# A change to a kernel

A Trainium2 kernel in Tile for eight cores. Each change is traced through the code before it is run; then its result is given, and at the end why.

## The inputs

From the reference program:

~~~python
D_MODEL = 1024
BATCH = 1
SEQ = 1024
DEPTH = 1
HEAD_DIM = 64
FOX_HEADS = 8
DIL_GROUPS = ((128, 1), (512, 4), (2048, 16))
DIL_HEADS_PER_GROUP = 4
N_DIL_GROUPS = len(DIL_GROUPS)
DIL_HEADS = N_DIL_GROUPS * DIL_HEADS_PER_GROUP
QK_HEADS = FOX_HEADS + DIL_HEADS
FOX_WIDTH = FOX_HEADS * HEAD_DIM
DIL_WIDTH = DIL_HEADS * HEAD_DIM
DIL_OUT_WIDTH = DIL_HEADS_PER_GROUP * HEAD_DIM
Q_BLOCK = 128
NUM_BUCKETS = 32
REL_MAX_DISTANCE = 2048
N_GROUPS = 4
EXPERTS_PER_GROUP = 8
N_EXPERTS = N_GROUPS * EXPERTS_PER_GROUP
TOP_K_IN_GROUP = 2
EXPERT_HIDDEN = D_MODEL // 2
MOE_BLOCK = 128
EPS = 1e-6
OFF_FOX_Q = 0
OFF_FOX_K = OFF_FOX_Q + FOX_WIDTH
OFF_FOX_V = OFF_FOX_K + FOX_WIDTH
OFF_FOX_F = OFF_FOX_V + FOX_WIDTH
OFF_DIL_Q = OFF_FOX_F + FOX_HEADS
OFF_DIL_K = OFF_DIL_Q + DIL_WIDTH
OFF_DIL_V = OFF_DIL_K + DIL_WIDTH
OFF_GATE_A = OFF_DIL_V + DIL_WIDTH
OFF_GATE_B = OFF_GATE_A + D_MODEL
N_IN = OFF_GATE_B + D_MODEL
kernel_name = 'hybrid_fox_dilated_hmoe_adaln'
def setup_float32(seed: int = 0) -> dict:
    key = jax.random.key(0)
    ks = jax.random.split(key, 21)
    def nrm(k, shape, scale):
        return jax.random.normal(k, shape, jnp.float32) * scale
    return {
        'x': nrm(ks[0], (BATCH, SEQ, D_MODEL), 1.0),
        'c': nrm(ks[1], (BATCH, D_MODEL), 1.0),
        'rel_bias_table': nrm(ks[2], (NUM_BUCKETS, DIL_HEADS), 0.5),
        'w_ada': nrm(ks[3], (DEPTH, D_MODEL, 6 * D_MODEL), D_MODEL ** -0.5),
        'b_ada': nrm(ks[4], (DEPTH, 6 * D_MODEL), 0.02),
        'norm1_g': 1.0 + nrm(ks[5], (DEPTH, D_MODEL), 0.02),
        'w_in': nrm(ks[6], (DEPTH, D_MODEL, N_IN), D_MODEL ** -0.5),
        'b_forget': 3.0 + nrm(ks[7], (DEPTH, FOX_HEADS), 0.1),
        'q_gain': 1.0 + nrm(ks[8], (DEPTH, QK_HEADS, HEAD_DIM), 0.02),
        'k_gain': 1.0 + nrm(ks[9], (DEPTH, QK_HEADS, HEAD_DIM), 0.02),
        'w_branch_a': nrm(ks[10], (DEPTH, FOX_WIDTH, D_MODEL), FOX_WIDTH ** -0.5),
        'w_branch_b': nrm(ks[11], (DEPTH, DIL_OUT_WIDTH, D_MODEL), DIL_OUT_WIDTH ** -0.5),
        'w_out': nrm(ks[12], (DEPTH, D_MODEL, D_MODEL), D_MODEL ** -0.5),
        'norm2_g': 1.0 + nrm(ks[13], (DEPTH, D_MODEL), 0.02),
        'w_router_group': nrm(ks[14], (DEPTH, D_MODEL, N_GROUPS), D_MODEL ** -0.5),
        'b_router_group': nrm(ks[15], (DEPTH, N_GROUPS), 0.01),
        'w_router_expert': nrm(ks[16], (DEPTH, D_MODEL, N_EXPERTS), D_MODEL ** -0.5),
        'b_router_expert': nrm(ks[17], (DEPTH, N_EXPERTS), 0.01),
        'w1': nrm(ks[18], (DEPTH, N_EXPERTS, D_MODEL, EXPERT_HIDDEN), D_MODEL ** -0.5),
        'w3': nrm(ks[19], (DEPTH, N_EXPERTS, D_MODEL, EXPERT_HIDDEN), D_MODEL ** -0.5),
        'w2': nrm(ks[20], (DEPTH, N_EXPERTS, EXPERT_HIDDEN, D_MODEL), EXPERT_HIDDEN ** -0.5),
    }
def setup_float32(seed=0):
    import zlib
    import numpy as np
    out = dict(_drawn_inputs(seed))
    spreads = {}
    factors = {'norm1_g': 3.046,
     'q_gain': 5.198,
     'k_gain': 4.619,
     'b_router_group': 62.49,
     'b_router_expert': 16.047,
     'norm2_g': 4.147}
    for name, (base, spread) in spreads.items():
        noise = np.random.default_rng([zlib.crc32(name.encode()), seed]).standard_normal(out[name].shape)
        drawn = base * np.exp(spread * noise) if base else spread * noise
        out[name] = __import__('jax').numpy.asarray(drawn.astype(out[name].dtype))
    for name, factor in factors.items():
        out[name] = (out[name] * factor).astype(out[name].dtype)
    return out
def setup_inputs():
    return {k: jnp.asarray(v).astype(jnp.bfloat16) for k, v in setup_float32(0).items()}
~~~

## The kernel

This version passes the check below. Parts that the changes do not touch are left out, as marked.

~~~python
import numpy as np
import concourse.bass as bass
import concourse.tile as tile
from concourse import mybir
F32 = mybir.dt.float32
F16 = mybir.dt.float16
BF = mybir.dt.bfloat16
ACT = mybir.ActivationFunctionType
ALU = mybir.AluOpType
AX = mybir.AxisListType
ALL8 = [list(range(8))]
NEG = -1.0e30
# ... lines 13 to 25 left out
def _bucket(dist):
    nb, md = 32, 2048
    me = nb // 2
    d = np.maximum(dist, 1).astype(np.float32)
    large = me + (np.log(d / me) / np.log(md / me) * (nb - me)).astype(np.int32)
    large = np.minimum(large, nb - 1)
    return np.where(dist < me, dist, large).astype(np.int32)
def _onehot(m, dil, ok):
    out = np.zeros((33, len(m)), np.float32)
    b = _bucket(np.clip(m, 0, None) * dil)
# ... lines 36 to 41 left out
def _consts():
    c = {}
    eye = np.eye(128, dtype=np.float32)
    q = np.arange(128)[:, None]
    k = np.arange(128)[None, :]
    c["eye"] = eye
    c["cmask"] = np.where(k <= q, 0.0, NEG)
    c["tri"] = (q <= k).astype(np.float32)
    c["stri"] = (q < k).astype(np.float32)
    c["ones"] = np.ones((128, 128), np.float32)
    pm0 = np.zeros((128, 128), np.float32)
    pm1 = np.zeros((128, 128), np.float32)
# ... lines 54 to 58 left out
    z = np.arange(640)
    m = 383 - z
    c["oh0"] = _onehot(m, 1, (m >= 0) & (m <= 128))
    z = np.arange(320)
# ... lines 63 to 65 left out
    c["oh2"] = _onehot(np.where(ok, m // 4, 0), 16, ok)
    c["oh"] = np.concatenate([c["oh0"], c["oh1"], c["oh2"]], 1)
    c["packb"] = np.concatenate([c[n] for n in ("cmask", "tri", "stri", "pm0", "pm1")], 1)
    c["iota"] = np.tile(np.arange(1024, dtype=np.float32)[None, :], (128, 1))
    tok = (np.arange(8)[None, :] * 128 + np.arange(128)[:, None]).astype(np.float32)
    c["tokid"] = tok
    return c
def kernel(tc: tile.TileContext, ins: dict, outs: list) -> None:
    nc = tc.nc
    out = outs[0]
    C = _consts()
# ... lines 77 to 79 left out
    V, S, G, T, D = nc.vector, nc.scalar, nc.gpsimd, nc.tensor, nc.sync
    x = ins["x"][0]
    w_in = ins["w_in"][0].rearrange("(k p) n -> p k n", p=128)
    from contextlib import ExitStack
    es = ExitStack()
    with es:
        cp = es.enter_context(tc.sbuf_pool(name="consts", bufs=1))
        bp_ = es.enter_context(tc.sbuf_pool(name="big", bufs=1))
        ap = cp
        def big(name, shape, dt, off, bufs=1, tag=None):
            kw = {"tag": tag} if tag else {}
            return bp_.tile(shape, dt, name=name, offset=int(off * 1024), bufs=bufs, **kw)
        dp = es.enter_context(tc.tile_pool(name="dram", bufs=1, space=bass.MemoryType.DRAM))
        def const(name, dt, eng=None):
            arr = C[name]
            t = cp.tile(list(arr.shape), dt, name="c_" + name)
            h = nc.inline_tensor(arr.astype(mybir.dt.np(dt)) if hasattr(mybir.dt, "np") else arr, name="k_" + name)
            (eng or G).dma_start(out=t[:], in_=h[:, :])
            return t
# ... lines 99 to 110 stand in the diff
        V.tensor_copy(eyef[:], eyeb[:])
        onesb = cp.tile([128, 128], BF, name="onesb")
        V.memset(onesb[:], 1.0)
        bada = cp.tile([48, 128], BF, name="bada")
        S.dma_start(out=bada[:], in_=ins["b_ada"][0].rearrange("(a p) -> a p", p=128))
        ngl = cp.tile([16, 128], BF, name="ngl")
        S.dma_start(out=ngl[0:8, :], in_=ins["norm1_g"][0].rearrange("(a p) -> a p", p=128))
        S.dma_start(out=ngl[8:16, :], in_=ins["norm2_g"][0].rearrange("(a p) -> a p", p=128))
        epst = cp.tile([128, 2], F32, name="epst")
# ... lines 120 to 126 left out
        for n, o, w in groups:
            wt[n] = big("w_" + n, [128, 8, w], BF, off)
            off += w * 16 / 1024
        wg = [big("wg%d" % i, [128, 8, 512], BF, 60.125 + 8 * i) for i in range(4)]
        def after(t, dep):
            D.dma_start(out=t.bitcast(F16), in_=dep)
        def load_w(i, dep=None):
# ... lines 134 to 137 left out
                g_ = i - len(groups)
                t, o, w = wg[g_], OFF_GA + 512 * g_, 512
            if dep is not None:
# ... lines 141 to 149 stand in the diff
        V.memset(tab[32:33, :], 1.0)
# ... lines 151 to 158 stand in the diff
        ps_cm = tc.psum_pool(name="ps1", bufs=1)
        pp = ps_cm.__enter__()
        ptx = pp.tile([128, 8, 128], BF, name="ptx", tag="tr", bufs=2)
        for k in range(8):
            T.transpose(ptx[:, k, :], xs[:, 128 * k:128 * k + 128], eyeb[:])
# ... lines 164 to 167 left out
        pss = pp.tile([128, 512], F32, name="pss", tag="pj", bufs=2)
        for k in range(8):
            T.matmul(pss[:, 0:128], onesb[:], sq[:, k, :], start=(k == 0), stop=(k == 7))
        rstd = cp.tile([128, 128], F32, name="rstd")
        def mk_rstd(dst, src):
            S.activation(dst, src, ACT.Sqrt, bias=epst[:, 0:1], scale=1.0 / 1024)
            V.reciprocal(dst, dst)
        mk_rstd(rstd[:], pss[:, 0:128])
        xn = big("xn", [128, 8, 128], F32, 121.125)
        V.tensor_tensor(xn[:], xT[:], rstd[:].unsqueeze(1).to_broadcast([128, 8, 128]), ALU.mult)
        cf = cp.tile([128, 8], F32, name="cf")
        th = cp.tile([128, 8], F32, name="cth")
        S.activation(th[:], csb[:], ACT.Exp, scale=-1.0)
        V.tensor_scalar(th[:], th[:], 1.0, 0.0, ALU.add, ALU.add)
        V.reciprocal(th[:], th[:])
        V.tensor_tensor(cf[:], th[:], csb[:], ALU.mult)
        chl = cp.tile([128, 8, 2], F16, name="chl")
        V.tensor_copy(chl[:, :, 0], cf[:])
        V.tensor_tensor(chl[:, :, 1], cf[:], chl[:, :, 0], ALU.subtract)
        pm = pp.tile([128, 512], F32, name="pmod", tag="pj", bufs=2)
# ... lines 188 to 191 left out
        mymod = cp.tile([128, 6], F32, name="mymod")
        pmc = cp.tile([128, 12], F32, name="pmc")
        V.tensor_copy(pmc[:], pm[:, 0:12])
        pmv = pmc[:].rearrange("p (j t) -> p j t", t=2)
        V.tensor_tensor(mymod[:], pmv[:, :, 0], pmv[:, :, 1], ALU.add)
        dep16 = cp.tile([1, 2], F16, name="dep16")
        V.tensor_copy(dep16[:, 0:1], mymod[0:1, 0:1])
        load_w(1, dep16[:, 0:1])
        allmod = cp.tile([128, 8, 6], F32, name="allmod")
        with tc.collective(replica_groups=ALL8, shared_outs=[allmod[:]], sems=1) as cc:
            inc = cc.remote_dma_broadcast_einops(allmod[:], mymod[:], remote_sem=cc.sems[0], repeat="R p f -> S p R f")
            cc.wait_inc(cc.sems[0], inc, acquire=[allmod[:]])
        pt0 = pp.tile([128, 8, 128], BF, name="ptb", tag="tr", bufs=2)
        T.transpose(pt0[:, 0, 0:48], bada[:], eyeb[0:48, 0:48])
        T.transpose(pt0[:, 1, 0:16], ngl[:], eyeb[0:16, 0:16])
        modT = cp.tile([128, 48], F32, name="modT")
        V.tensor_copy(dep16[:, 1:2], allmod[0:1, 7, 0:1])
        load_w(2, dep16[:, 1:2])
        load_w(3, dep16[:, 1:2])
        load_w(4, dep16[:, 1:2])
        gT = cp.tile([128, 16], F32, name="gT")
        V.tensor_copy(gT[:], pt0[:, 1, 0:16])
        V.tensor_tensor(modT[:], allmod[:].rearrange("p r f -> p (r f)"), pt0[:, 0, 0:48], ALU.add)
        a1 = cp.tile([128, 8], F32, name="a1")
        a2 = cp.tile([128, 8], F32, name="a2")
        V.scalar_tensor_tensor(a1[:], modT[:, 8:16], 1.0, gT[:, 0:8], ALU.add, ALU.mult)
        V.scalar_tensor_tensor(a2[:], modT[:, 32:40], 1.0, gT[:, 8:16], ALU.add, ALU.mult)
        b1, b2 = modT[:, 0:8], modT[:, 24:32]
# ... lines 220 to 225 stand in the diff
        V.tensor_copy(ghl[:, 0], gp[:])
        V.tensor_tensor(ghl[:, 1], gp[:], ghl[:, 0], ALU.subtract)
        for a in range(0, 1280, 512):
            b = min(1280, a + 512)
            p = pp.tile([128, 512], F32, name="pgain", tag="S", bufs=3)
# ... lines 231 to 235 left out
        def modulate(xn, a, b, hh, hl):
            for k in range(8):
                S.activation(hh[:, k, :], xn[:, k, :], ACT.Identity, bias=b[:, k:k + 1], scale=a[:, k:k + 1])
                V.tensor_scalar(xn[:, k, :], xn[:, k, :], a[:, k:k + 1], b[:, k:k + 1], ALU.mult, ALU.add)
# ... lines 240 to 242 left out
        FA, FD = 514, 896
        sendA = big("sendA", [128, 8, FA], F16, 132.25)
        sendD = big("sendD", [128, 8, FD], F16, 140.5)
        sDv = sendD[:].rearrange("p (j q) f -> p j q f", q=2)
        def proj(n, w):
            p = pp.tile([128, 512], F32, name="pj_" + n, tag="S", bufs=3)
# ... lines 249 to 253 left out
        def rms(pv, nh, gain_off, hlt, dup):
# ... lines 255 to 257 left out
            V.tensor_reduce(ss[:, 0:nh], sq_[:, 0:nh, :], AX.X, ALU.add)
# ... lines 259 to 261 left out
            if gain_off is None:
                V.tensor_tensor(qn[:, 0:nh, :], pv, ss[:, 0:nh].unsqueeze(2).to_broadcast([128, nh, 64]), ALU.mult)
            else:
                for h in range(nh):
                    V.scalar_tensor_tensor(qn[:, h, :], pv[:, h, :], ss[:, h:h + 1],
                                           gains[:, gain_off + 64 * h:gain_off + 64 * h + 64], ALU.mult, ALU.mult)
            S.activation(hlt[:, 0:nh, 0:64], qn[:, 0:nh, :], ACT.Copy)
            G.tensor_tensor(hlt[:, 0:nh, 64:128], qn[:, 0:nh, :], hlt[:, 0:nh, 0:64], ALU.subtract)
            if dup:
                G.tensor_copy(hlt[:, 0:nh, 128:192], hlt[:, 0:nh, 0:64])
        def trans(hlt, nh, off):
            p = pp.tile([128, 8, 128], F16, name="tr", tag="tr", bufs=2)
            for h in range(nh):
                T.transpose(p[:, h, :], hlt[:, h, off:off + 128], eyeh[:])
# ... lines 276 to 286 stand in the diff
        rms(p[:].rearrange("p (h e) -> p h e", e=64), 8, None, t, False)
        load_w(6, t[0:1, 0, 0:1])
        V.tensor_copy(sendA[:, :, 256:384], trans(t, 8, 0)[:])
        p = proj("fv", 512)
        pv = p[:].rearrange("p (h e) -> p h e", e=64)
        S.copy(sendA[:, :, 384:448], pv)
        load_w(7, sendA[0:1, 0, 384:385])
        V.tensor_tensor(sendA[:, :, 448:512], pv, sendA[:, :, 384:448], ALU.subtract)
# ... lines 295 to 297 left out
        V.tensor_tensor(z[:], p[:, 0:8], bfg[:], ALU.add)
        V.tensor_scalar(za[:], z[:], -1.0, 0.0, ALU.mult, ALU.add)
        V.tensor_tensor(za[:], za[:], z[:], ALU.min)
        S.activation(za[:], za[:], ACT.Exp)
        S.activation(za[:], za[:], ACT.Ln, bias=1.0)
# ... lines 303 to 308 stand in the diff
            for a in range(0, nv, 512):
                b = min(nv, a + 512)
                p = pp.tile([128, 512], F32, name="pbias", tag="pj", bufs=2)
                T.matmul(p[0:1, 0:b - a], tab[:, g:g + 1], oh[:, o0 + a:o0 + b], start=True, stop=True)
                V.tensor_copy(vec[:, a:b], p[0:1, 0:b - a])
            dv = dp.tile([1, 640], BF, name="dvec%d" % g)
            G.dma_start(out=dv[:, 0:nv], in_=vec[:, 0:nv])
            if g == 0:
                bt = cp.tile([128, w], BF, name="bt%d" % g)
                dv2 = dp.tile([1, 640], BF, name="dvec_s")
                G.dma_start(out=dv2[:, 0:638], in_=dv[:, bass.ds(1 - par, 638)])
                base = dv2[:, 0:1]
                src = bass.AP(base.tensor, base.offset, [[2, 128], [1, 384]])
                G.dma_start(out=bt[:], in_=src)
            else:
                base = dv[:, 0:1]
                src = bass.AP(base.tensor, base.offset, [[1, 64], [1, 256]])
                if g == 1:
                    bt12 = cp.tile([128, 2, 256], BF, name="bt12")
                G.dma_start(out=bt12[0:64, g - 1], in_=src)
                G.dma_start(out=bt12[64:128, g - 1], in_=src)
            bias.append(bt)
        rA = big("rA", [128, 8, FA], F16, 154.5)
        rD = big("rD", [128, 8, FD], F16, 162.75)
        with tc.collective(replica_groups=ALL8, shared_outs=[rA[:]], sems=1) as cc:
            inc = cc.remote_dma_broadcast_einops(rA[:], sendA[:], remote_sem=cc.sems[0], rearrange="R p S f -> S p R f")
            cc.wait_inc(cc.sems[0], inc, acquire=[rA[:]])
# ... lines 336 to 342 left out
        def cp_eng(o, i):
            cnt[0] += 1
            if cnt[0] % 2:
                V.tensor_copy(o, i)
            else:
                S.copy(o, i)
        def par_evac(tr, h0, off):
            for q in range(2):
                src = tr[:, h0:h0 + 4, :].rearrange("c j (i s q) -> c j q s i", q=2, s=2)[:, :, q]
                cp_eng(sDv[:, :, q, off:off + 64].rearrange("c j (s i) -> c j s i", s=2), src)
        def unit(kind, g, pv4):
            if kind == "q":
# ... lines 355 to 357 left out
                p_ = pp.tile([128, 8, 128], F16, name="tr", tag="tr", bufs=2)
# ... lines 359 to 363 left out
            elif kind == "k":
# ... lines 365 to 368 left out
                tr = trans(t, 4, 0)
                if g == 0:
                    for q in range(2):
                        cp_eng(sDv[:, :, q, K0[0]:K0[0] + 128], tr[:, 0:4, :])
                else:
                    par_evac(tr, 0, K0[g])
            else:
# ... lines 376 to 380 left out
                else:
                    t = new_hl()
                    S.copy(t[:, 0:4, 0:64], pv4)
# ... lines 384 to 393 stand in the diff
                V.tensor_tensor(lfp[:, b, :], lfp[:, b - 1, :], lfv[:, b - 1, :], ALU.add)
            lfs = ap.tile([128, 8], F32, name="lfs")
            V.tensor_tensor(lfs[:], lfp[:, :, 0], lfp[:, :, 1], ALU.add)
# ... lines 397 to 399 left out
            pc = pp.tile([128, 512], F32, name="pcum", tag="pj", bufs=2)
# ... lines 401 to 407 left out
            cr = ap.tile([8, 3, 128], F16, name="cr")
            V.tensor_scalar(cs[:], pc[0:8, 0:128], -1.0, 0.0, ALU.mult, ALU.add)
            for i in range(3):
                V.tensor_copy(cr[:, i, :], cs[:])
# ... lines 412 to 418 stand in the diff
            if gi == 3:
                fox_cum()
# ... lines 421 to 423 left out
        with tc.collective(replica_groups=ALL8, shared_outs=[rD[:]], sems=1) as cc:
            inc = cc.remote_dma_broadcast_einops(rD[:], sendD[:], remote_sem=cc.sems[0], rearrange="R p S f -> S p R f")
            cc.wait_inc(cc.sems[0], inc, acquire=[rD[:]])
        wa2 = big("wa2", [128, 8, 1024], BF, 0)
        wav = ins["w_branch_a"][0].rearrange("(h p) n -> p h n", p=64)
        wb2 = big("wb2", [128, 4, 1024], BF, 16)
        wbv = ins["w_branch_b"][0].rearrange("(h p) n -> p h n", p=64)
        wo = big("wo", [128, 8, 1024], BF, 24.125)
        def load_branch(dep, dep2):
            for t, v in ((wa2, wav), (wb2, wbv)):
                after(t[0:1, 0, 0:1], dep)
                D.dma_start(out=t[0:64], in_=v)
                after(t[64:65, 0, 0:1], dep2)
                D.dma_start(out=t[64:128], in_=v)
        load_branch(rD[0:1, 0, 0:1], rD[64:65, 0, 0:1])
        def load_wo(dep):
            after(wo[0:1, 0, 0:1], dep)
            D.dma_start(out=wo[:], in_=ins["w_out"][0].rearrange("(k p) n -> p k n", p=128))
        wr = cp.tile([128, 8, 36], BF, name="wr")
        D.dma_start(out=wr[:, :, 0:4], in_=ins["w_router_group"][0].rearrange("(k p) n -> p k n", p=128))
        D.dma_start(out=wr[:, :, 4:36], in_=ins["w_router_expert"][0].rearrange("(k p) n -> p k n", p=128))
# ... lines 445 to 451 stand in the diff
            t3 = big("w3_%d" % e, [128, 8, 512], BF, pieces[3 * e + 1])
            t2 = big("w2_%d" % e, [128, 4, 1024], BF, pieces[3 * e + 2])
            ew.append((t1, t3, t2))
        def load_piece(e, i, dep=None):
            if dep is not None:
                after(ew[e][i][0:1, 0, 0:1], dep)
            src = ins[("w1", "w3", "w2")[i]][0, e].rearrange("(k p) n -> p k n", p=128)
            D.dma_start(out=ew[e][i][:], in_=src)
# ... lines 460 to 467 stand in the diff
                V.tensor_reduce(nm[:, i:i + 1], sp, AX.X, ALU.max)
            if len(ranges) > 1:
                V.tensor_scalar(nm[:, 2:3], nm[:, 0:1], nm[:, 1:2], -1.0, ALU.max, ALU.mult)
            else:
                V.tensor_scalar(nm[:, 2:3], nm[:, 0:1], -1.0, 0.0, ALU.mult, ALU.add)
# ... lines 473 to 475 left out
            if len(ranges) > 1:
                V.tensor_tensor(l[:, 0:1], l[:, 0:1], l[:, 1:2], ALU.add)
            V.reciprocal(l[:, 3:4], l[:, 0:1])
            return l[:, 3:4]
        def finish(po, rl, q0):
            o = at.tile([128, 128], F32, name="o32", tag="o32", bufs=2)
            yhl = at.tile([128, 128], F16, name="yhl", tag="yhl", bufs=2)
            V.tensor_scalar(o[:, 0:64], po[:, 0:64], rl, 0.0, ALU.mult, ALU.add)
            V.scalar_tensor_tensor(o[:, 64:128], po[:, 64:128], rl, o[:, 0:64], ALU.mult, ALU.add)
            V.tensor_copy(yhl[:, 0:64], o[:, 64:128])
            V.tensor_tensor(yhl[:, 64:128], o[:, 64:128], yhl[:, 0:64], ALU.subtract)
            pt = pp.tile([128, 8, 128], F16, name="ptr", tag="tr", bufs=2)
            T.transpose(pt[:, 0, :], yhl[:], eyeh[:])
            return pt
        def transposes(P, cols, PT):
            pt = pp.tile([128, 8, 128], F16, name="ptr", tag="tr", bufs=2)
            for i, (lo, n) in enumerate(cols):
                T.transpose(pt[0:n, i, :], P[:, lo:lo + n], eyeh[:])
            full = [i for i, (lo, n) in enumerate(cols) if n == 128]
            nf = len(full)
            cp_eng(PT[:, 0:nf, :], pt[:, 0:nf, :])
            for i, (lo, n) in enumerate(cols):
                if n != 128:
                    cp_eng(PT[0:n, i, :], pt[0:n, i, :])
        tg = big("tg", [128, 2, 8, 128], F32, 176.75)
        gn = [0]
        def gate_work(n):
            for _ in range(n):
# ... lines 504 to 507 left out
                p = pp.tile([128, 256], F32, name="pg", tag="pg", bufs=1)
                for c2 in range(2):
                    c4 = 2 * (u % 2) + c2
                    for h in (hh, hl):
                        for k in range(8):
                            T.matmul(p[:, 128 * c2:128 * c2 + 128], wg[u // 2][:, k, 128 * c4:128 * c4 + 128], h[:, k, :],
                                     start=(h is hh and k == 0), stop=(h is hl and k == 7))
                c0 = 2 * (u % 4)
                S.activation(tg[:, u // 4, c0:c0 + 2, :], p[:].rearrange("p (c t) -> p c t", t=128), ACT.Tanh, scale=0.5)
        def fox_a(b):
            n = 128 * (b + 1)
            rngs = []
            for h0 in range(0, b + 1, 4):
                h1 = min(b + 1, h0 + 4)
# ... lines 522 to 532 stand in the diff
        def fox_b(b, st):
            P, rl = st
            PT = big("PT", [128, 8, 128], F16, 136.25, bufs=2, tag="PT")
            transposes(P, [(128 * c, 128) for c in range(b + 1)], PT)
            po = pp.tile([128, 512], F32, name="po", tag="pj", bufs=2)
            for c in range(b + 1):
# ... lines 539 to 546 stand in the diff
        vg = []
        qord = big("qord", [128, 6, 4, 128], F16, 142.25)
        def dil_prep():
            for g in (1, 2):
                vsrc = big("vsrc%d" % g, [128, 2, 256], F16, 149.25 + g)
                for s in range(2):
                    cp_eng(vsrc[:, s, :].rearrange("p (b i) -> p b i", i=32), rD[:, :, V0[g] + 32 * s:V0[g] + 32 * s + 32])
                vt = big("vg%d" % g, [128, 2, 2, 128], F16, 147.25 + 1 * g)
                pt = pp.tile([128, 8, 128], F16, name="ptr", tag="tr", bufs=2)
                for s in range(2):
                    for c in range(2):
                        T.transpose(pt[:, 2 * s + c, :], vsrc[:, s, 128 * c:128 * c + 128], eyeh[:])
                cp_eng(vt[:].rearrange("p s c e -> p (s c) e"), pt[:, 0:4, :])
                vg.append(vt)
            for g in range(3):
                for v, off in enumerate((Q0[g], QS[g])):
                    for s in range(2):
                        cp_eng(qord[:, 2 * g + v, :, 64 * s:64 * s + 64].rearrange("p b (c i) -> p b c i", i=32),
                               rD[:, :, off + 32 * s:off + 32 * s + 32].rearrange("p (b c) i -> p b c i", c=2))
        def dil_a(b):
            Sa = pp.tile([128, 512], F32, name="S", tag="S", bufs=3)
            Sb = pp.tile([128, 512], F32, name="S", tag="S", bufs=3)
# ... lines 569 to 587 left out
        def dil_b(b, st):
# ... lines 589 to 593 left out
            for g in (1, 2):
                base = 512 + (g - 1) * wg_
                for c in range((wg_ + 127) // 128):
                    n = min(128, wg_ - 128 * c)
                    if n == 128:
                        gparts[g].append((len(cols), n, c))
                        cols.append((base + 128 * c, n))
                    else:
                        short.append((g, base + 128 * c, n, c))
            for g, lo, n, c in short:
                gparts[g].append((len(cols), n, c))
                cols.append((lo, n))
            transposes(P, cols, PT)
            po = pp.tile([128, 512], F32, name="po", tag="pj", bufs=2)
            for g in (1, 2):
                for idx, n, c in gparts[g]:
                    for s in range(2):
                        T.matmul(po[64 * s:64 * s + 64, 0:128], PT[0:n, idx, 64 * s:64 * s + 64], vg[g - 1][0:n, s, c, :],
                                 start=(g == 1 and c == 0), stop=False, skip_group_check=True)
# ... lines 613 to 619 stand in the diff
        b2b = big("b2b", [128, 1024], F16, 126.125)
        g2b = big("g2b", [128, 1024], F16, 116.125)
        wrs = cp.tile([128, 2, 8, 36], F16, name="wrs")
        rcst = cp.tile([128, 36], F32, name="rcst")
        vecs = cp.tile([128, 32], F32, name="vecs")
        rows = big("rows", [32, 2, 128], F16, 128.125)
        def rows_prep():
            for i, v in enumerate((g1h[:], a2[:], b2, modT[:, 40:48])):
                G.tensor_copy(vecs[:, 8 * i:8 * i + 8], v)
            p = pp.tile([128, 512], F32, name="prow", tag="pj", bufs=2)
            T.transpose(p[0:32, 0:128], vecs[:], eyef[:])
            V.tensor_copy(rows[:, 0], p[0:32, 0:128])
            V.tensor_tensor(rows[:, 1], p[0:32, 0:128], rows[:, 0], ALU.subtract)
        def bcast(i, d2):
            dst = (g1b, a2b, b2b, g2b)[i]
# ... lines 635 to 643 stand in the diff
            wbs = big("wbs", [128, 2, 8, 36], F16, 130.5)
            for vec, dst in ((a2[:], wrs), (b2, wbs)):
                G.tensor_tensor(wtmp[:], wr[:], vec.unsqueeze(2).to_broadcast([128, 8, 36]), ALU.mult)
                G.tensor_copy(dst[:, 0], wtmp[:])
                G.tensor_tensor(dst[:, 1], wtmp[:], dst[:, 0], ALU.subtract)
            prc = pp.tile([128, 512], F32, name="prc", tag="pj", bufs=2)
            T.matmul(prc[:, 0:36], onesb[0:1, :], br[:], start=True, stop=False)
            for w_ in range(2):
# ... lines 652 to 706 stand in the diff
            lv = ml[:, 4 * c2:4 * c2 + 4, :].rearrange("p c t -> p (c t)")
            S.copy(hv, ta[:])
            V.tensor_tensor(lv, ta[:], hv, ALU.subtract)
        for i in range(9, 11):
            load_piece(i // 3, i % 3, mh[0:1, 0, 0:1])
# ... lines 712 to 715 left out
        xhT = big("xhT", [128, 8, 128], F16, 152.25)
        xlT = big("xlT", [128, 8, 128], F16, 154.25)
        u = big("u", [128, 1024], F32, 158.25)
# ... lines 719 to 725 stand in the diff
            V.tensor_tensor(xm[:, c0], p[:], g1b[:, c0], ALU.mult)
            V.tensor_tensor(xm[:, c0], xm[:, c0], xs[:, c0], ALU.add)
            S.copy(xh[:, c0], xm[:, c0])
            junk = big("junk", [128, 512], BF, 136.25, bufs=2, tag="junk")
            S.activation(junk[:], xm[:, c0], ACT.Square, accum_out=st[:, d2:d2 + 1])
# ... lines 731 to 737 stand in the diff
        V.tensor_tensor(st[:, 2:3], st[:, 0:1], st[:, 1:2], ALU.add)
        mk_rstd(st[:, 3:4], st[:, 2:3])
        rs2 = st[:, 3:4]
        h2t = big("h2t", [128, 1024], F16, 156.25)
# ... lines 742 to 753 stand in the diff
                T.matmul(pr[:, 0:36], m[:, k, :], wrs[:, w_, k, :], start=(n_ == 0), stop=(n_ == 23))
                n_ += 1
        lg = mg.tile([128, 36], F32, name="lg")
        V.scalar_tensor_tensor(lg[:], pr[:, 0:36], rs2, rcst[:], ALU.mult, ALU.add)
        sm = mg.tile([128, 16], F32, name="sm")
        V.tensor_reduce(sm[:, 0:1], lg[:, 0:4], AX.X, ALU.max)
        V.tensor_scalar(sm[:, 1:2], sm[:, 0:1], -1.0, 0.0, ALU.mult, ALU.add)
# ... lines 761 to 763 left out
        V.tensor_scalar(gm[:], lg[:, 0:4], sm[:, 0:1], -NEG, ALU.is_lt, ALU.mult)
# ... lines 765 to 770 left out
        V.tensor_scalar(sm[:, 3:4], t8[:, 0:1], -1.0, 0.0, ALU.mult, ALU.add)
        S.activation(sm[:, 4:5], t8[:, 1:2], ACT.Exp, bias=sm[:, 3:4])
        V.scalar_tensor_tensor(sm[:, 5:6], sm[:, 4:5], 1.0, sm[:, 2:3], ALU.add, ALU.mult)
# ... lines 774 to 777 left out
        V.tensor_scalar(W[:], elf, t8[:, 1:2], sm[:, 6:7], ALU.is_ge, ALU.mult)
        V.tensor_tensor(W[:], W[:], ee[:], ALU.mult)
        We = mg.tile([128, 8, 4], F32, name="We")
        with tc.collective(replica_groups=ALL8, shared_outs=[We[:]], sems=1) as cc:
# ... lines 782 to 794 stand in the diff
        V.tensor_scalar(posm[:], sel[:].rearrange("p b e -> p (b e)"), -4096.0, 4096.0, ALU.mult, ALU.add)
        V.tensor_tensor(posm[:], ppos[:, 0:32], posm[:], ALU.add)
        iw = mg.tile([128, 8, 4, 2], F16, name="iw")
        V.tensor_copy(iw[:, :, :, 0], tokid[:].unsqueeze(2).to_broadcast([128, 8, 4]))
        V.tensor_copy(iw[:, :, :, 1], We[:])
        ps_cm.__exit__(None, None, None)
        ps_cm = tc.psum_pool(name="ps4", bufs=1)
        pp = ps_cm.__enter__()
        Sel = big("Sel", [128, 8, 4, 128], F16, 132.25)
        for b in range(8):
            for e in range(4):
                V.tensor_scalar(Sel[:, b, e, :], iota[:, 0:128], posm[:, 4 * b + e:4 * b + e + 1], 0.0, ALU.is_equal, ALU.add)
        pidx = pp.tile([128, 512], F32, name="pidx", tag="m", bufs=4)
# ... lines 808 to 813 left out
        for e in range(4):
            V.tensor_scalar(SelW[:, e, :], iota[:], idw[:, 2 * e:2 * e + 1], idw[:, 2 * e + 1:2 * e + 2], ALU.is_equal, ALU.mult)
        xsel = big("xsel", [128, 8, 512], F16, 148.25)
        for k in range(8):
            p = pp.tile([128, 512], F32, name="pxs", tag="m", bufs=4)
            for b in range(8):
                T.matmul(p[:], h2a[:, b, 128 * k:128 * k + 128], Sel[:, b].rearrange("p e s -> p (e s)"), start=(b == 0), stop=(b == 7))
            cp_eng(xsel[:, k, :], p[:])
        ye = big("ye", [128, 4, 1024], BF, 162.75)
        acs = []
        for e in range(4):
            t1, t3, t2 = ew[e]
            p1 = pp.tile([128, 512], F32, name="p1", tag="m", bufs=4)
            p3 = pp.tile([128, 512], F32, name="p3", tag="m", bufs=4)
            for p_, tw in ((p1, t1), (p3, t3)):
# ... lines 829 to 834 left out
            V.scalar_tensor_tensor(th_[:], th_[:], 1.0, p1[:], ALU.add, ALU.mult)
            ac = big("ac", [128, 4, 128], BF, 140.25, bufs=4, tag="ac")
            V.scalar_tensor_tensor(ac[:].rearrange("p c t -> p (c t)"), th_[:], 0.5, p3[:], ALU.mult, ALU.mult)
# ... lines 838 to 844 stand in the diff
            p = pp.tile([128, 512], F32, name="pf", tag="m2", bufs=4)
            for r in range(8):
                T.matmul(p[:, 0:CW], eyeb[:], rps[d][:, r, :], start=(r == 0), stop=(r == 7))
            V.tensor_tensor(ob[:], p[:, 0:CW], xmt[:, CW * d:CW * d + CW], ALU.add)
            fin = big("fin%d" % d, [128, 8, CW], BF, offs["fin"][d])
            with tc.collective(replica_groups=ALL8, shared_outs=[fin[:]], sems=1) as cc:
                inc = cc.remote_dma_broadcast_einops(fin[:], ob[:], remote_sem=cc.sems[0], repeat="R p f -> S p R f")
                cc.wait_inc(cc.sems[0], inc, acquire=[fin[:]])
            D.dma_start(out=out[0].rearrange("(r p) d -> p r d", p=128)[:, :, CW * d:CW * d + CW], in_=fin[:])
        for d in range(ND):
            for e in range(4):
                p = pp.tile([128, 512], F32, name="py", tag="m2", bufs=4)
                for hc in range(4):
                    T.matmul(p[:, 0:CW], acs[e][:, hc, :], ew[e][2][:, hc, CW * d:CW * d + CW], start=(hc == 0), stop=(hc == 3))
                V.tensor_tensor(ye[:, e, CW * d:CW * d + CW], p[:, 0:CW], g2b[:, CW * d:CW * d + CW], ALU.mult)
            part = big("part%d" % d, [128, 8, CW], BF, offs["part"][d])
            for b in range(8):
                p = pp.tile([128, 512], F32, name="pc", tag="m2", bufs=4)
                for e in range(4):
                    T.matmul(p[:, 0:CW], SelW[:, e, 128 * b:128 * b + 128], ye[:, e, CW * d:CW * d + CW], start=(e == 0), stop=(e == 3))
                cp_eng(part[:, b, :], p[:, 0:CW])
            rp = big("rp%d" % d, [128, 8, CW], BF, offs["rp"][d])
            rps.append(rp)
            with tc.collective(replica_groups=ALL8, shared_outs=[rp[:]], sems=1) as cc:
                inc = cc.remote_dma_broadcast_einops(rp[:], part[:], remote_sem=cc.sems[0], rearrange="R p S f -> S p R f")
                cc.wait_inc(cc.sems[0], inc, acquire=[rp[:]])
# ... lines 871 to 873 left out
        ps_cm.__exit__(None, None, None)
~~~

## The check

Each version is built for the chip and then run in the instruction-level simulator with its race detector on. The run must end, and the outputs must be finite and agree with the reference within bounds. A version can fail by a data race, a semaphore race, a deadlock, NaN or inf, wrong values, a read of memory that it has not written, or a refusal by the build. The simulator fills memory that was never written with NaN and refuses most reads of bytes that still belong to an earlier tile. Tile gives a tile its slot at its first write; tiles of one tag take their slots in the order in which the code first writes them, while other ready work may be reordered; a deadlock over slots is found when the kernel is built.

## Change 1, to the kernel above

~~~diff
--- before.py
+++ after.py
@@ -99,12 +99,12 @@
         eyeb = const("eye", BF, S)
         csb = cp.tile([128, 8], BF, name="csb")
         D.dma_start(out=csb[:], in_=ins["c"][0].rearrange("(p k) -> p k", k=8))
-        xs = big("xs", [128, 1024], BF, 188.75)
-        D.dma_start(out=xs[:], in_=x)
         wada = big("wada", [128, 8, 768], BF, 92.125)
         wv = ins["w_ada"][0].rearrange("(p k) n -> p k n", k=8)
         D.dma_start(out=wada[:, 0:4, :], in_=wv[:, 0:4, :])
         S.dma_start(out=wada[:, 4:8, :], in_=wv[:, 4:8, :])
+        xs = big("xs", [128, 1024], BF, 188.75)
+        D.dma_start(out=xs[:], in_=x)
         eyeh = cp.tile([128, 128], F16, name="eyeh")
         V.tensor_copy(eyeh[:], eyeb[:])
         eyef = cp.tile([128, 128], F32, name="eyef")
@@ -141,9 +141,6 @@
                 after(t[0:1, 0, 0:1], dep)
             D.dma_start(out=t[:], in_=w_in[:, :, o:o + w])
         load_w(0)
-        grow = big("grow", [1, 2, 1280], BF, 104.125)
-        G.dma_start(out=grow[:, 0], in_=ins["q_gain"][0:1].rearrange("o h e -> o (h e)"))
-        G.dma_start(out=grow[:, 1], in_=ins["k_gain"][0:1].rearrange("o h e -> o (h e)"))
         bfg = cp.tile([128, 8], BF, name="bfg")
         G.dma_start(out=bfg[:], in_=ins["b_forget"][0:1, :].to_broadcast([128, 8]))
         tab = cp.tile([33, 3], BF, name="tab")
@@ -151,8 +148,6 @@
         rel = ins["rel_bias_table"].rearrange("b (g h) -> b g h", h=4)
         with nc.allow_non_contiguous_dma(reason="tiny table"):
             G.dma_start(out=tab[0:32, :].unsqueeze(2), in_=rel[:, :, bass.ds(jj, 1)])
-        oh = big("c_oh", [33, 1280], BF, 162.75)
-        G.dma_start(out=oh[:], in_=nc.inline_tensor(C["oh"].astype(mybir.dt.np(BF)), name="k_oh")[:, :])
         packb = const("packb", BF)
         cmask, tri, stri, pm0, pm1 = (packb[:, 128 * i:128 * i + 128] for i in range(5))
         tokid = const("tokid", F16)
@@ -220,6 +215,11 @@
         g1h = cp.tile([128, 8], F32, name="g1h")
         V.tensor_scalar(g1h[:], modT[:, 16:24], 0.5, 0.0, ALU.mult, ALU.add)
         gains = big("gains", [128, 1280], F32, 127.125)
+        grow = big("grow", [1, 2, 1280], BF, 104.125)
+        for i in range(2):
+            G.dma_start(out=grow[:, i, 0:1].bitcast(F16), in_=dep16[:, 0:1])
+        G.dma_start(out=grow[:, 0], in_=ins["q_gain"][0:1].rearrange("o h e -> o (h e)"))
+        G.dma_start(out=grow[:, 1], in_=ins["k_gain"][0:1].rearrange("o h e -> o (h e)"))
         gp = big("gp", [1, 1280], F32, 109.25)
         ghl = big("ghl", [1, 2, 1280], BF, 114.25)
         V.tensor_tensor(gp[:], grow[:, 0], grow[:, 1], ALU.mult)
@@ -276,11 +276,12 @@
             return p
         def new_hl():
             return big("hlt", [128, 8, 192], F16, 104.125, bufs=3, tag="hlt")
+        G.memset(sendA[64:128, :, 0:128], 1.0)
         p = proj("fq", 512)
         t = new_hl()
         rms(p[:].rearrange("p (h e) -> p h e", e=64), 8, 0, t, True)
         load_w(5, t[0:1, 0, 0:1])
-        V.tensor_copy(sendA[:, :, 0:128], trans(t, 8, 0)[:])
+        V.tensor_copy(sendA[0:64, :, 0:128], trans(t, 8, 0)[0:64])
         S.copy(sendA[:, :, 128:256], trans(t, 8, 64)[:])
         p = proj("fk", 512)
         t = new_hl()
@@ -303,6 +304,9 @@
         V.scalar_tensor_tensor(z[:], z[:], 0.0, za[:], ALU.min, ALU.subtract)
         V.tensor_copy(sendA[:, :, 512], z[:])
         V.tensor_tensor(sendA[:, :, 513], z[:], sendA[:, :, 512], ALU.subtract)
+        oh = big("c_oh", [33, 1280], BF, 162.75)
+        G.dma_start(out=oh[0:1, 0:1].bitcast(F16), in_=sendA[0:1, 0, 256:257])
+        G.dma_start(out=oh[:], in_=nc.inline_tensor(C["oh"].astype(mybir.dt.np(BF)), name="k_oh")[:, :])
         bias = []
         for g, (o0, nv, w) in enumerate(((0, 640, 384), (640, 320, 256), (960, 320, 256))):
             vec = big("vec%d" % g, [1, 640], BF, 165.5 + 1.5 * g)
@@ -384,10 +388,9 @@
                     V.tensor_tensor(t[:, 0:4, 64:128], pv4, t[:, 0:4, 0:64], ALU.subtract)
                     par_evac(trans(t, 4, 0), 0, V0[g])
         lfp = ap.tile([128, 8, 2], F32, name="lfp")
-        crow = cp.tile([3, 8, 128], F16, name="crow")
-        ones3 = cp.tile([3, 128], F16, name="ones3")
-        V.memset(ones3[:], 1.0)
+        k1 = cp.tile([67, 8, 128], F16, name="k1")
         def fox_cum():
+            G.tensor_copy(k1[0:64], rA[0:64, :, 256:384])
             lfv = rA[:, :, 512:514]
             V.memset(lfp[:, 0, :], 0.0)
             for b in range(1, 8):
@@ -412,7 +415,7 @@
                 if i < 2:
                     V.tensor_tensor(cs[:], cs[:], cr[:, i, :], ALU.subtract)
             for i in range(3):
-                G.dma_start(out=crow[i:i + 1, :, :], in_=cr[:, i, :])
+                G.dma_start(out=k1[64 + i:65 + i, :, :], in_=cr[:, i, :])
         units = [("q", 0), ("q", 1), ("q", 2), ("k", 0), ("k", 1), ("k", 2), ("v", 0), ("v", 1), ("v", 2)]
         for gi in range(5):
             p = proj("d%d" % gi, 512 if gi < 4 else 256)
@@ -445,7 +448,7 @@
         br = cp.tile([1, 36], BF, name="br")
         D.dma_start(out=br[:, 0:4], in_=ins["b_router_group"][0:1, :])
         D.dma_start(out=br[:, 4:36], in_=ins["b_router_expert"][0:1, :])
-        pieces = (40.25, 48.25, 92.125, 100.125, 108.125, 60.125, 68.125, 76.125, 84.125, 0, 8, 124.125)
+        pieces = (40.125, 48.125, 92.125, 100.125, 108.125, 60.125, 68.125, 76.125, 84.125, 0, 8, 124.125)
         ew = []
         for e in range(4):
             t1 = big("w1_%d" % e, [128, 8, 512], BF, pieces[3 * e])
@@ -460,8 +463,10 @@
         iota = big("iota", [128, 1024], F16, 118.25)
         D.dma_start(out=iota[:], in_=nc.inline_tensor(C["iota"].astype(mybir.dt.np(F16)), name="k_iota")[:, :])
         at = cp
-        sendB = big("sendB", [128, 8, 192], F16, 121.125)
-        rB = big("rB", [128, 8, 192], F16, 173.5)
+        sendB = big("sendB", [128, 8, 128], F16, 121.125)
+        sendY = big("sendY", [128, 8, 64], F16, 123.125)
+        rB = big("rB", [128, 8, 128], F16, 140.25)
+        rY = big("rY", [128, 8, 64], F16, 175.5)
         def softmax_exp(ranges, P):
             nm = at.tile([128, 4], F32, name="nm", tag="nm", bufs=4)
             for i, (sp, po) in enumerate(ranges):
@@ -522,11 +527,10 @@
                 Sp = pp.tile([128, 512], F32, name="S", tag="S", bufs=3)
                 o = Sp[:, 0:128 * (h1 - h0)]
                 rngs.append((o, 128 * h0))
-                T.matmul(o, rA[:, b, 0:128], rA[:, h0:h1, 256:384], start=True, stop=False)
+                T.matmul(o, rA[0:67, b, 0:128], k1[:, h0:h1, :], start=True, stop=False)
                 if h1 == b + 1:
                     T.matmul(Sp[:, 128 * (b - h0):128 * (h1 - h0)], eyeb[:], cmask, start=False, stop=False, skip_group_check=True)
-                T.matmul(o, rA[:, b, 128:256], rA[:, h0:h1, 256:384], start=False, stop=False)
-                T.matmul(o, ones3[:], crow[:, h0:h1, :], start=False, stop=True)
+                T.matmul(o, rA[:, b, 128:256], rA[:, h0:h1, 256:384], start=False, stop=True)
             P = big("P", [128, 1024], F16, 132.25, bufs=2, tag="P")
             rl = softmax_exp(rngs, P)
             return P, rl
@@ -539,8 +543,8 @@
                 T.matmul(po[:, 0:128], PT[:, c, :], rA[:, c, 384:512], start=(c == 0), stop=(c == b))
             pt = finish(po, rl, b)
             cp_eng(sendB[:, b, 0:128], pt[:, 0, :])
-            if b == 0:
-                load_wo(sendB[0:1, 0, 0:1])
+            if b == 7:
+                load_wo(sendB[0:1, 7, 0:1])
             if b in piece_at:
                 for i in piece_at[b]:
                     load_piece(i // 3, i % 3, sendB[0:1, b, 0:1])
@@ -613,7 +617,7 @@
             for c in range(nk):
                 T.matmul(po[:, 0:128], PT[:, c, :], rD[:, k0 + c, V0[0]:V0[0] + 128], start=False, stop=(c == nk - 1), skip_group_check=True)
             pt = finish(po, rl, b)
-            cp_eng(sendB[:, 2 * b:2 * b + 2, 128:192].rearrange("p c (s i) -> p c s i", s=2),
+            cp_eng(sendY[:, 2 * b:2 * b + 2, :].rearrange("p c (s i) -> p c s i", s=2),
                    pt[:, 0, :].rearrange("p (s c i) -> p c s i", s=2, c=2))
         g1b = big("g1b", [128, 1024], F32, 56.125)
         a2b = big("a2b", [128, 1024], F16, 124.125)
@@ -635,9 +639,9 @@
             p = pp.tile([128, 512], F32, name="pbc", tag="pj", bufs=2)
             for k in range(4):
                 r = 8 * i + 4 * d2 + k
-                for w_ in range(2):
+                for w_ in range(2 if i == 0 else 1):
                     T.matmul(p[:, 128 * k:128 * k + 128], eyeh[0:32, r:r + 1].to_broadcast([32, 128]), rows[:, w_],
-                             start=(w_ == 0), stop=(w_ == 1))
+                             start=(w_ == 0), stop=(w_ == (1 if i == 0 else 0)))
             S.copy(dst[:, 512 * d2:512 * d2 + 512], p[:])
         def router_prep():
             wtmp = big("wtmp", [128, 8, 36], F32, 129.125)
@@ -652,55 +656,59 @@
                 for k in range(8):
                     T.matmul(prc[:, 0:36], onesb[:], wbs[:, w_, k, :], start=False, stop=(w_ == 1 and k == 7))
             V.tensor_copy(rcst[:], prc[:, 0:36])
-        piece_at = {1: (0,), 2: (1,), 3: (2,), 4: (3,), 5: (4,)}
-        steps = [(fox_a, fox_b, b) for b in range(8)] + [(dil_a, dil_b, b) for b in range(4)]
+        piece_at = {6: (0,), 5: (1,), 4: (2,), 3: (3,), 2: (4,)}
+        steps = [(fox_a, fox_b, b) for b in (7, 6, 5, 4, 3, 2, 1, 0)] + [(dil_a, dil_b, b) for b in (3, 2, 1, 0)]
+        def a2a(dst, src):
+            with tc.collective(replica_groups=ALL8, shared_outs=[dst[:]], sems=1) as cc:
+                inc = cc.remote_dma_broadcast_einops(dst[:], src[:], remote_sem=cc.sems[0], rearrange="R p S f -> S p R f")
+                cc.wait_inc(cc.sems[0], inc, acquire=[dst[:]])
+        rows_prep()
         prev = None
         for n, (fa, fb, b) in enumerate(steps):
-            if n == 1:
-                rows_prep()
-            if n == 3:
-                router_prep()
-            if 3 <= n < 11:
-                bcast((n - 3) // 2, (n - 3) % 2)
             if n == 6:
                 dil_prep()
             st = fa(b)
-            if n % 3 != 2:
+            if n in (0, 1, 3, 5, 7, 9):
                 gate_work(1)
             if prev is not None:
                 prev[0](prev[1], prev[2])
+                if n == 8:
+                    a2a(rB, sendB)
             prev = (fb, b, st)
+            if n == 3:
+                router_prep()
         prev[0](prev[1], prev[2])
         gate_work(8)
-        with tc.collective(replica_groups=ALL8, shared_outs=[rB[:]], sems=1) as cc:
-            inc = cc.remote_dma_broadcast_einops(rB[:], sendB[:], remote_sem=cc.sems[0], rearrange="R p S f -> S p R f")
-            cc.wait_inc(cc.sems[0], inc, acquire=[rB[:]])
-        ps_cm.__exit__(None, None, None)
+        a2a(rY, sendY)
+        pas = []
+        for c2 in range(2):
+            pa = pp.tile([128, 512], F32, name="pa", tag="S", bufs=3)
+            for c4 in range(4):
+                c = 4 * c2 + c4
+                for h in range(8):
+                    T.matmul(pa[:, 128 * c4:128 * c4 + 128], wa2[:, h, 128 * c:128 * c + 128], rB[:, h, 0:128], start=(h == 0), stop=(h == 7))
+            ta = big("ta", [128, 512], F32, 154.5, bufs=2, tag="ta")
+            V.scalar_tensor_tensor(ta[:], tg[:, 0, 4 * c2:4 * c2 + 4, :].rearrange("p c t -> p (c t)"), 1.0, pa[:], ALU.add, ALU.mult)
+            pas.append(ta)
+        for n in range(8):
+            bcast(n // 2, n % 2)
         for i in range(5, 9):
-            load_piece(i // 3, i % 3, rB[0:1, 0, 0:1])
-        ps_cm = tc.psum_pool(name="ps3", bufs=1)
-        pp = ps_cm.__enter__()
+            load_piece(i // 3, i % 3, rY[0:1, 0, 0:1] if i > 6 else sendY[0:1, 4, 0:1])
         mg = cp
         mg = cp
         ydn = cp.tile([128, 4, 128], F16, name="ydn")
         for j in range(4):
-            V.tensor_copy(ydn[:, j, :].rearrange("c (i s q) -> c q s i", q=2, s=2), rB[:, 2 * j:2 * j + 2, 128:192].rearrange("c q (s i) -> c q s i", s=2))
+            V.tensor_copy(ydn[:, j, :].rearrange("c (i s q) -> c q s i", q=2, s=2), rY[:, 2 * j:2 * j + 2, :].rearrange("c q (s i) -> c q s i", s=2))
         mh = big("mh", [128, 8, 128], F16, 132.25)
         ml = big("ml", [128, 8, 128], F16, 134.25)
         for c2 in range(2):
-            pa = pp.tile([128, 512], F32, name="pa", tag="b", bufs=4)
-            pb = pp.tile([128, 512], F32, name="pb", tag="b", bufs=4)
+            pb = pp.tile([128, 512], F32, name="pb", tag="S", bufs=3)
             for c4 in range(4):
                 c = 4 * c2 + c4
-                o = pa[:, 128 * c4:128 * c4 + 128]
-                for h in range(8):
-                    T.matmul(o, wa2[:, h, 128 * c:128 * c + 128], rB[:, h, 0:128], start=(h == 0), stop=(h == 7))
-                o = pb[:, 128 * c4:128 * c4 + 128]
                 for j in range(4):
-                    T.matmul(o, wb2[:, j, 128 * c:128 * c + 128], ydn[:, j, :], start=(j == 0), stop=(j == 3))
-            ta = big("ta", [128, 512], F32, 136.25, bufs=2, tag="ta")
-            tb = big("tb", [128, 512], F32, 140.25, bufs=2, tag="tb")
-            V.scalar_tensor_tensor(ta[:], tg[:, 0, 4 * c2:4 * c2 + 4, :].rearrange("p c t -> p (c t)"), 1.0, pa[:], ALU.add, ALU.mult)
+                    T.matmul(pb[:, 128 * c4:128 * c4 + 128], wb2[:, j, 128 * c:128 * c + 128], ydn[:, j, :], start=(j == 0), stop=(j == 3))
+            ta = pas[c2]
+            tb = big("tb", [128, 512], F32, 144.25, bufs=2, tag="tb")
             V.scalar_tensor_tensor(tb[:], tg[:, 1, 4 * c2:4 * c2 + 4, :].rearrange("p c t -> p (c t)"), 1.0, pb[:], ALU.add, ALU.mult)
             G.tensor_tensor(ta[:], ta[:], tb[:], ALU.add)
             hv = mh[:, 4 * c2:4 * c2 + 4, :].rearrange("p c t -> p (c t)")
@@ -719,7 +727,7 @@
         st = mg.tile([128, 8], F32, name="st")
         for d2 in range(2):
             c0 = slice(512 * d2, 512 * d2 + 512)
-            p = pp.tile([128, 512], F32, name="pmix", tag="b", bufs=4)
+            p = pp.tile([128, 512], F32, name="pmix", tag="pj", bufs=2)
             for m in (mh, ml):
                 for c in range(8):
                     T.matmul(p[:], m[:, c, :], wo[:, c, c0], start=(m is mh and c == 0), stop=(m is ml and c == 7))
@@ -731,7 +739,7 @@
             V.tensor_tensor(xl[:, c0], xm[:, c0], xh[:, c0], ALU.subtract)
             G.tensor_tensor(u[:, c0], xm[:, c0], a2b[:, c0], ALU.mult)
             for src, dst in ((xh, xhT), (xl, xlT)):
-                pt = pp.tile([128, 4, 128], F16, name="pth", tag="t3", bufs=2)
+                pt = pp.tile([128, 4, 128], F16, name="pth", tag="tr", bufs=2)
                 for k in range(4):
                     T.transpose(pt[:, k, :], src[:, 512 * d2 + 128 * k:512 * d2 + 128 * k + 128], eyeh[:])
                 cp_eng(dst[:, 4 * d2:4 * d2 + 4, :], pt[:])
@@ -742,12 +750,11 @@
         for d2 in range(2):
             c0 = slice(512 * d2, 512 * d2 + 512)
             V.scalar_tensor_tensor(h2t[:, c0], u[:, c0], rs2, b2b[:, c0], ALU.mult, ALU.add)
-        load_piece(3, 2)
-        h2a = big("h2a", [128, 8, 1024], F16, 24.25)
+        h2a = big("h2a", [128, 8, 1024], F16, 24.125)
         with tc.collective(replica_groups=ALL8, shared_outs=[h2a[:]], sems=1) as cc:
             inc = cc.remote_dma_broadcast_einops(h2a[:], h2t[:], remote_sem=cc.sems[0], repeat="R p f -> S p R f")
             cc.wait_inc(cc.sems[0], inc, acquire=[h2a[:]])
-        pr = pp.tile([128, 512], F32, name="pr", tag="b", bufs=4)
+        pr = pp.tile([128, 256], F32, name="pr", tag="pg", bufs=1)
         n_ = 0
         for m, w_ in ((xhT, 0), (xhT, 1), (xlT, 0)):
             for k in range(8):
@@ -782,13 +789,14 @@
             inc = cc.remote_dma_broadcast_einops(We[:], W[:].rearrange("p (s f) -> p s f", f=4), remote_sem=cc.sems[0],
                                                  rearrange="R p S f -> S p R f")
             cc.wait_inc(cc.sems[0], inc, acquire=[We[:]])
+        load_piece(3, 2, We[0:1, 0, 0:1].bitcast(F16)[:, 0:1])
         sel = mg.tile([128, 8, 4], BF, name="sel")
         V.tensor_scalar(sel[:], We[:], 0.0, 0.0, ALU.is_gt, ALU.add)
         spf = mg.tile([128, 8, 4], BF, name="spf")
         V.memset(spf[:, 0, :], 0.0)
         for b in range(1, 8):
             V.tensor_tensor(spf[:, b, :], spf[:, b - 1, :], sel[:, b - 1, :], ALU.add)
-        ppos = pp.tile([128, 512], F32, name="ppos", tag="b", bufs=4)
+        ppos = pp.tile([128, 512], F32, name="ppos", tag="S", bufs=3)
         T.matmul(ppos[:, 0:32], stri, sel[:].rearrange("p b e -> p (b e)"), start=True, stop=False)
         T.matmul(ppos[:, 0:32], onesb[:], spf[:].rearrange("p b e -> p (b e)"), start=False, stop=True)
         posm = mg.tile([128, 32], F32, name="posm")
@@ -838,7 +846,7 @@
             acs.append(ac)
         ND = 2
         CW = 1024 // ND
-        offs = dict(part=(16, 40.25), rp=(24.25, 32.25), fin=(48.25, 92.125))
+        offs = dict(part=(16, 40.125), rp=(24.125, 32.125), fin=(48.125, 92.125))
         rps = []
         def collect(d):
             ob = big("ob", [128, CW], BF, 186, bufs=2, tag="ob")
~~~

### Trace

1. Hunks in order.
 - `xs` is created and loaded after `wada`, on D.
 - `grow` (104.125 KiB) is loaded after `gains`, behind two one-element DMAs from `dep16`.
 - `c_oh` (162.75) is loaded after the forget gate, behind a one-element DMA from `sendA`.
 - `sendA[64:128,:,0:128]` becomes 1.0, and only rows 0:64 get the transposed q.
 - `crow`/`ones3` become `k1` [67,8,128].
 - `pieces`, `h2a` and `offs` move by 0.125 KiB.
 - `sendB`/`rB` are split into `sendB`/`rB` and `sendY`/`rY`.
 - The fox scores go from three products to two.
 - `load_wo` moves to b == 7; `bcast` drops the low half for i > 0.
 - Steps run in descending order; `rB` is exchanged at n == 8 and `rY` after the loop.
 - Pool ps3 goes; its tiles take tags S, pj, tr and pg. `ta` moves to 154.5, `tb` to 144.25.
 - `load_piece(3, 2)` moves behind `We`.

2. `xs`: the load still precedes the transposes that read `xs[:, 128 * k:...]`. Only the order on D changes.

3. `grow`: `dep16[:, 0:1]` is written by `V.tensor_copy(dep16[:, 0:1], mymod[0:1, 0:1])`, well above the new lines. Both sides of each small DMA are [1,1] and, by the bitcast, F16, so no cast arises. The full rows then overwrite elements 0 of both halves; same bytes, so Tile orders the write after the write. The reader `V.tensor_tensor(gp[:], grow[:, 0], grow[:, 1], ...)` follows. Bytes 104.125–109.125 touch neither `wada` (92.125–104.125) nor `gp` (109.25).

4. `c_oh`: the source `sendA[0:1, 0, 256:257]` is written by the "fk" copy. The one-element write is covered by the full load, and `T.matmul(p[0:1, 0:b - a], tab..., oh...)` comes after. The tile ends at 165.25; `vec` starts at 165.5, and `rA` ends at 154.5 KiB + 8224 B = 162.53. Clear.

5. Do the ones rows survive? The memset covers partitions 64–127, columns 0:128. The next writer of those columns is `sendA[0:64, :, 0:128]`, the other half; `S.copy(sendA[:, :, 128:256], ...)` is other columns. So `rA[64:67, b, 0:128]` is 1.0 from every sender. `trans` returns a [128,8,128] tile, and [0:64] gives [64,8,128], matching the output.

6. The fox sum. Columns 0:128 held [qh; ql], 128:256 hold [ql; qh], keys hold [kh; kl]. Before: qh·kh + ql·kl + ql·kh + qh·kl + cum. Now `rA[0:67]` against `k1` gives qh·kh + cum, and the second product gives ql·kh + qh·kl. Only ql·kl is lost, about 2^-22 relative. Harmless.

7. Is `k1` wholly written? Rows 0:64 come from `G.tensor_copy(k1[0:64], rA[0:64, :, 256:384])` (SBUF both sides, legal on GpSimd); rows 64, 65, 66 from DMAs of `cr[:, i, :]`, 1024 values each. All 67 contraction rows are written in `fox_cum`, at gi == 3, before any `fox_a`. Both operands start at partition 0. The group has start on the first, stop on the last; the mask matmul adds between them. Space: `k1` costs 2 KiB per partition as `crow` did.

8. Exchange layout. `sendB` 121.125–123.125, `sendY` 123.125–124.125, `a2b` from 124.125. `rB` 140.25–142.25 lies between `PT` (136.25 + 4) and `qord` (142.25); it lies over the tail of `sendA` (to 140.28) and over `sendD`, whose exchanges are finished with by then. `rY` 175.5–176.5 is inside `rD` (to 176.75), whose last reads are the dil steps; `a2a(rY, sendY)` is after `prev[0]` for the last of them.

9. Is `sendB` complete when it is sent? n = 0 computes `fox_a(7)`; n = 1 runs `fox_b(7)`; n = 8 runs `dil_a(3)`, then `fox_b(0)`, then `a2a(rB, sendB)`. All eight slices are written. `sendY[:, 2b:2b+2]` for b = 3, 2, 1, 0 covers 0..7, the last after the loop, before its exchange. `dil_prep` at n = 6 precedes n = 8.

10. Dependencies of the loads. b = 7 reads `sendB[0:1, 7, 0:1]` just after its copy; b = 6..2 read their own slice. `load_piece(5..8)` overwrites `wg` at 60.125–92.125. Are gates left over? Six calls in the loop plus `gate_work(8)`: the old loop made eight calls plus eight, and only eight units fit `wg[u // 2]`, so the hidden lines must cap the count. Eight units finish before the reuse.

11. Weight offsets. `wo` 24.125–40.125, `w1_0` to 48.125, `w3_0` to 56.125, `g1b` from there. Formerly `w3_0` ended at 56.25 and overlapped `g1b`, which was written first; with the new order (pieces before `bcast`) that overlap would have blocked `g1b` for ever. The shift by 0.125 removes it. `h2a` fits `wo`; `rp0`, `rp1` fit `h2a`; `part1` and `fin0` fit `w1_0` and `w3_0`, dead by then.

12. PSUM: tags tr 2, pj 2, S 3, pg 1 are eight banks. `pa` takes two S slots and both free after their `ta`; `pb` and `ppos` follow. `pr` [128,256] fits pg, `pth` fits tr. In `pa` the four column groups complete one after another, so, as the Trainium skill's PSUM page says, a later first matmul clears only status bits, not the finished data. No printed line still names tag "b" or "t3"; the hidden ones cannot be inspected.

13. `bcast`: i = 0 keeps two products; others have start and stop both true on one matmul, with F16 destinations, a loss near 2^-11. `rows` is filled by `rows_prep()` before the loop, and its overlap with `gains` (to 132.125) is released after the projections.

14. `ta` at 154.5–158.5 holds two live tiles in two slots. It lies over `rA` (dead after fox), and `xlT` (154.25) and `h2t` (156.25) come over it later. Can they block? `xlT` is written after `pmix`, which needs `mh`/`ml`, written by the last reads of `ta`. The chain goes forward only. `tb` 144.25–148.25 is over `qord`, dead after dil.

15. `load_piece(3, 2, We...)`: `We` is F32, so the bitcast of [1,1] gives two halves and [:,0:1] is [1,1], legal as F16 on both sides. The low half could look like an F16 NaN; the piece's full DMA overwrites the copy of it, which leaves open the small DMA's own read. The bytes 124.125–132.125 last held `a2b`, `b2b`, `rows`, `wtmp`, `wbs`; their reads (for `u`, `h2t`, in `bcast` and in `router_prep`) precede `We`. The load waits on nothing that the queue behind it feeds.

16. Weighing: the riskiest new access is the read of `rA[0:67, b, 0:128]` against `k1`; the memset of rows 64:128 with the copy limited to `[0:64]`, and the three DMAs to `k1[64 + i...]`, close it. The second risk, a slot cycle at `g1b`, is closed by 48.125 + 8 = 56.125. Apart from the small DMA's read in step 15, what remains is in unprinted lines. The forecast is that the version passes.

Verdict before the run: it passes the check (chance of passing: 83 in 100).

### Result

The version passed the check.

## Why change 1 passed

A near version deadlocked:

~~~text
concourse.bass_interp.DeadlockException: Deadlock detected!
Tile h2a_1980 (needed by I-1981, InstRemoteDMABroadcastHostgenTriggerAnt from kernel.py::754) is waiting for a slot of tag 'offset=24832 bytes=16384 bufs=1 align_bytes=32' of pool 'big' (bufs=1); live tiles on the bytes of that tag's free slots: w1_0_821.
If tiles on the same bytes must be live at the same time, give one of them other bytes, for example with offset= or a larger ring window.
Core 0, ins I-1983, InstRemoteDMABroadcastHostgenTriggerAnt from kernel.py::755 deadlocked waiting for instruction I-1981, InstRemoteDMABroadcastHostgenTriggerAnt from kernel.py::754 to complete in instruction I-1983
[cut]
~~~

From that version to this one:

~~~diff
--- before.py
+++ after.py
@@ -751,5 +751,5 @@
             c0 = slice(512 * d2, 512 * d2 + 512)
             V.scalar_tensor_tensor(h2t[:, c0], u[:, c0], rs2, b2b[:, c0], ALU.mult, ALU.add)
-        h2a = big("h2a", [128, 8, 1024], F16, 24.25)
+        h2a = big("h2a", [128, 8, 1024], F16, 24.125)
         with tc.collective(replica_groups=ALL8, shared_outs=[h2a[:]], sems=1) as cc:
             inc = cc.remote_dma_broadcast_einops(h2a[:], h2t[:], remote_sem=cc.sems[0], repeat="R p f -> S p R f")
@@ -847,5 +847,5 @@
         ND = 2
         CW = 1024 // ND
-        offs = dict(part=(16, 40.25), rp=(24.25, 32.25), fin=(48.25, 92.125))
+        offs = dict(part=(16, 40.125), rp=(24.125, 32.125), fin=(48.125, 92.125))
         rps = []
         def collect(d):
~~~

The tightest place is the byte edge between `h2a` and `w1_0`. `pieces` puts `w1_0` at 40.125 KiB, byte 41088. `h2a` holds 8 × 1024 × 2 = 16384 bytes, so from 24.125 KiB (byte 24704) it ends exactly at 41088.

The near version had the same `pieces` but kept `h2a` at 24.25. That is the message's `offset=24832 bytes=16384`, ending at 41216, so 128 bytes fall inside `w1_0`. The message names the holder: `live tiles on the bytes of that tag's free slots: w1_0_821`.

The wait can never end. `piece_at` loads piece 0 in the fox steps, before `h2a` is first written. `w1_0` is freed only after its expert products (`t1` paired with `p1`), which need `xsel` (those matmuls are in left-out lines, but no printed line outside them reads it); `xsel` is computed from `h2a[:, b, 128 * k:128 * k + 128]`. The rule, from the section on the check and the message, is that a tile gets its slot at its first write and cannot take bytes of a live tile.

The kernel before the change was protected by matching numbers: 24.25 + 16 = 40.25, then the start of `w1_0`. The `offs` line moves too, but the message does not blame it; those tiles come after the first expert products.

On a chip. No chip run of this version is shown, and a pass in the simulator leaves that open.

The trace in hindsight. The forecast was right. Step 11 decided it: it put `wo` at 24.125–40.125, `w1_0` from there, and noted "`h2a` fits `wo`", which is the edge that the near version broke. Step 16 nevertheless ranked `k1` and `g1b` above that edge, and no step followed the cycle from `h2a` through `xsel` back to `w1_0`. The `g1b` cycle of step 11, for `pieces` left at 48.25 with the new order, is not run. Step 10 guessed a cap on gate units from left-out lines; the pass agrees with the guess but does not print the cap.

To carry over. When tiles at fixed offsets are shifted, add offset and size in bytes for every neighbour that stays live, and for any overlap ask whether the earlier tile's last read depends on the later tile.
